# A change to a kernel

A Trainium2 kernel in raw Bass. Each change is traced through the code before it is run; then its result is given, and at the end why.

## The inputs

From the reference program:

~~~python
D_MODEL = 2048
BATCH = 1
SEQ = 512
DEPTH = 1
DEC_BATCH = 8
DEC_SEQ = 8
PAST_LEN = 4096
PAGE_SIZE = 128
N_META = 16
MIX_W = D_MODEL
RET_HEADS = 4
RET_DK = (MIX_W // 2) // RET_HEADS
RET_DV = (MIX_W // 2) // RET_HEADS
RET_CHUNK = 128
RET_THETA = 10000.0
SWA_HD = 64
SWA_HEADS = (MIX_W // 2) // SWA_HD
SWA_KV_HEADS = 2
SWA_GROUP = SWA_HEADS // SWA_KV_HEADS
WINDOW = 128
BUF_LEN = min(WINDOW, PAST_LEN)
ROPE_THETA = 500000.0
ROT_DIM = SWA_HD // 4
FFN_HIDDEN = -(-8 * D_MODEL // (3 * 256)) * 256
ALPHA = (2.0 * DEPTH) ** 0.25
BETA = (8.0 * DEPTH) ** -0.25
LN_EPS = 1e-5
NEG_INF = -1e30
PROJ_SIZES = (RET_HEADS * RET_DK, RET_HEADS * RET_DK, RET_HEADS * RET_DV, RET_HEADS * RET_DV,
              SWA_HEADS * SWA_HD, SWA_KV_HEADS * SWA_HD, SWA_KV_HEADS * SWA_HD)
PROJ_W = sum(PROJ_SIZES)
kernel_name = "hymba_retention_swa_sink_deepnorm_step"
_drawn_inputs = setup_inputs
def setup_inputs(seed: int = 0) -> dict:
    key = jax.random.key(seed)
    ks = jax.random.split(key, 20)
    f32 = jnp.float32
    nrm = lambda k, shape, s: jax.random.normal(k, shape, f32) * s
    return {
        "x_prompt": nrm(ks[0], (BATCH, SEQ, D_MODEL), 1.0),
        "x_sample": nrm(ks[1], (DEC_BATCH, DEC_SEQ, D_MODEL), 1.0),
        "state_ret": nrm(ks[2], (DEPTH, DEC_BATCH, RET_HEADS, RET_DK, RET_DV), 0.5),
        "cache_swa_k": nrm(ks[3], (DEPTH, DEC_BATCH, BUF_LEN, SWA_KV_HEADS, SWA_HD), 1.0),
        "cache_swa_v": nrm(ks[4], (DEPTH, DEC_BATCH, BUF_LEN, SWA_KV_HEADS, SWA_HD), 1.0),
        "meta_tokens": nrm(ks[5], (N_META, D_MODEL), 1.0),
        "ln_emb_g": 1.0 + nrm(ks[6], (D_MODEL,), 0.02),
        "ln_emb_b": nrm(ks[7], (D_MODEL,), 0.02),
        "w_in": nrm(ks[8], (DEPTH, D_MODEL, PROJ_W), D_MODEL ** -0.5),
        "w_out": nrm(ks[9], (DEPTH, MIX_W, D_MODEL), BETA * MIX_W ** -0.5),
        "swa_sinks": nrm(ks[10], (DEPTH, SWA_HEADS), 0.5),
        "ln_mix_g": 1.0 + nrm(ks[11], (DEPTH, D_MODEL), 0.02),
        "ln_mix_b": nrm(ks[12], (DEPTH, D_MODEL), 0.02),
        "w_ffn_gate": nrm(ks[13], (DEPTH, D_MODEL, FFN_HIDDEN), D_MODEL ** -0.5),
        "w_ffn_up": nrm(ks[14], (DEPTH, D_MODEL, FFN_HIDDEN), D_MODEL ** -0.5),
        "w_ffn_down": nrm(ks[15], (DEPTH, FFN_HIDDEN, D_MODEL), BETA * FFN_HIDDEN ** -0.5),
        "ln_ffn_g": 1.0 + nrm(ks[16], (DEPTH, D_MODEL), 0.02),
        "ln_ffn_b": nrm(ks[17], (DEPTH, D_MODEL), 0.02),
    }
def setup_inputs(seed=0):
    import zlib
    import numpy as np
    out = dict(_drawn_inputs(seed))
    spreads = {}
    factors = {'swa_sinks': 8.0,
     'ln_mix_g': 2.794,
     'ln_mix_b': 2.792,
     'ln_ffn_g': 2.906,
     'ln_ffn_b': 2.826}
    for name, (base, spread) in spreads.items():
        noise = np.random.default_rng([zlib.crc32(name.encode()), seed]).standard_normal(out[name].shape)
        drawn = base * np.exp(spread * noise) if base else spread * noise
        out[name] = __import__('jax').numpy.asarray(drawn.astype(out[name].dtype))
    for name, factor in factors.items():
        out[name] = (out[name] * factor).astype(out[name].dtype)
    return out
~~~

## The kernel

This version passes the check below. Parts that the changes do not touch are left out, as marked.

~~~python
from contextlib import ExitStack, contextmanager
import numpy as np
import concourse.bass as bass
from concourse import mybir
F32 = mybir.dt.float32
F32R = mybir.dt.float32r
ALU = mybir.AluOpType
ACT = mybir.ActivationFunctionType
AX_X = mybir.AxisListType.X
P = 128
D = 2048
SEQ, N_META = 512, 16
DEC_B, DEC_T = 8, 8
PAST = 4096
HEADS, DK = 4, 256
HD, WINDOW, ROT = 64, 128, 16
# ... lines 17 to 19 left out
TP = N_META + SEQ
TS = DEC_B * DEC_T
T = TP + TS
NT = T // 2
KT = D // P
KP = 4
SLOTS = 4
# ... lines 27 to 30 left out
RET_BLOCKS = 8
# ... lines 32 to 43 left out
def shape_constants():
# ... lines 45 to 49 left out
    half = ROT // 2
# ... lines 51 to 91 left out
    pc = np.arange(P)[None, :]
# ... lines 93 to 101 left out
class Count:
    def __init__(self, eng, sem):
        self.eng, self.sem, self.base, self.n = eng, sem, 0, 0
    def link(self, ins, met=None):
        self.n += 1
        ins.then_inc(self.sem, 1)
# ... lines 108 to 119 left out
def hymba_step_kernel(nc, I, O):
    with ExitStack() as ctx:
# ... lines 122 to 136 left out
        xh, xl = at("xh", [P, KT, T], R0, F32R), at("xl", [P, KT, T], R1, F32R)
# ... lines 138 to 146 left out
        wh = at("wh", [P, SLOTS, KP, P], R4 + SLOTS * PIECE, F32R)
        wl = at("wl", [P, SLOTS, KP, P], R4 + 2 * SLOTS * PIECE, F32R)
        keep = Area(R4 + 3 * SLOTS * PIECE, END)
        ident = keep("ident", [P, P])
# ... lines 151 to 197 left out
        lg = sa("lg", [P, 2, 2, 2 * P])
# ... lines 199 to 222 left out
        G = ctx.enter_context(nc.psum_tensor("G", [P, 2, 2, 512], F32))
        A = ctx.enter_context(nc.psum_tensor("A", [P, 4, 512], F32))
        def gt(par):
            return G[:, par, :, 0:NT]
# ... lines 227 to 236 left out
        s_hi, s_lo, s_pe = sem("s_hi"), sem("s_lo"), sem("s_pe")
        g_free = [sem(f"g_free{i}") for i in range(2)]
# ... lines 239 to 250 left out
        s_l, s_lgx, s_negm, s_exp, s_pn, s_tr, s_pt, s_pv, s_smh, s_sml, s_qs = (sem(n) for n in ("s_l", "s_lgx", "s_negm", "s_exp", "s_pn", "s_tr", "s_pt", "s_pv", "s_smh", "s_sml", "s_qs"))
# ... lines 252 to 259 left out
        B_SWA = RET_BLOCKS * HEADS
        B_OUT = B_SWA + 10
        B_FFN = B_OUT + KT
        GU, DN = 2 * KP, KT // KP
# ... lines 264 to 266 left out
        U_IN = KT // 2
        U_OUT = U_IN + B_OUT // 2
        U_OUT2 = U_OUT + KT // 2
        U_FFN = U_OUT2 + KT // 2
        U_LOOP = U_FFN + KP
        U_LAST = U_LOOP + LOOPS * 2 * (KP + KT // 2)
# ... lines 273 to 289 left out
        def _(sp_):
            def pieces(b, src, col):
                for q in range(SLOTS):
                    wait_apart(sp_, s_lo, b * 4 + (q + 1), s_lo, 4)
                    sp_.dma_start(raw[:, q], src[q * 512:(q + 1) * 512, bass.ds(col, P)].rearrange(
                        "(k p) n -> p k n", p=P)).then_inc(raw_in[q], 16)
            def down(b, g, rb):
                for q in range(SLOTS):
                    sp_.wait_ge(s_lo, b * 4 + (q + 1))
                    sp_.dma_start(raw[:, q], w_down[bass.ds(g * 512, 512), bass.ds(rb * 512 + q * P, P)].rearrange(
                        "(k p) n -> p k n", p=P)).then_inc(raw_in[q], 16)
            def out_pieces(b, i, half):
                for q in range(SLOTS):
                    wait_apart(sp_, s_lo, b * 4 + (q + 1), s_lo, 4)
                    r0 = half * (D // 2) + q % 2 * 512
                    sp_.dma_start(raw[:, q], w_out[r0:r0 + 512, bass.ds(i * 256 + q // 2 * P, P)].rearrange(
                        "(k p) n -> p k n", p=P)).then_inc(raw_in[q], 16)
            def gate_up(b0, g, m0=0):
                with sp_.Fori(m0, KP) as m:
# ... lines 309 to 316 left out
            pieces(B_SWA, w_in, SK_COL)
            pieces(B_SWA + 1, w_in, SV_COL)
            with sp_.Fori(0, 8) as j:
                pieces(j + (B_SWA + 2), w_in, j * P + SQ_COL)
            for half in range(2):
                with sp_.Fori(0, KT // 2) as i:
                    out_pieces(i + (B_OUT + half * (KT // 2)), i, half)
            for p in range(2 * SLOTS):
                sp_.wait_ge(s_lo, B_FFN * 4 + (p + 1))
# ... lines 326 to 329 left out
                b0 = i * (2 * (GU + DN)) + B_LOOP
                gate_up(b0, i * 2 + 1)
                downs(b0 + GU, i * 2)
                gate_up(b0 + GU + DN, i * 2 + 2)
                downs(b0 + 2 * GU + DN, i * 2 + 1)
# ... lines 335 to 353 stand in the diff
            def down(b, gs, use, then=None):
                for q in range(SLOTS):
                    pe.wait_ge(s_lo, b * 4 + (q + 5))
                    pe.wait_ge(g_free[q % 2], use + q // 2)
                    for k in range(KP):
                        for w, x, one in ((wh, fh, k == 0), (wh, fl, False), (wl, fh, False)):
                            for n in range(2):
                                mm = pe.matmul(G[:, q % 2, n, 0:NT], w[:, q, k, :], x[:, gs, k, n * NT:(n + 1) * NT],
                                               start=one, stop=(k == KP - 1 and w is wl))
# ... lines 363 to 379 stand in the diff
                if k >= 2:
                    pe.wait_ge(g_free[k % 2], k // 2)
                for c, n in enumerate(IN_TILES):
                    if k == 0:
                        pe.wait_ge(s_xn, c + 1)
                    half, col = (c // 3, c % 3 * 128)
                    tr = pe.transpose(G[:, k % 2, half, col:col + n], xin[0:n, c, k * P:(k + 1) * P], ident[0:n, 0:n])
                tr.then_inc(s_xtr, 1)
            def part_a(h, c):
# ... lines 389 to 394 left out
                for i, x in enumerate((k_rot, k_rot, v_raw, v_raw)):
                    tr = pe.transpose(A[0:n, 0, i * P:(i + 1) * P], x[:, i % 2, t0:t0 + n], ident[:, :])
                tr.then_inc(s_kvT, 1)
# ... lines 398 to 405 left out
                for k in range(2):
                    mm = pe.matmul(A[0:n, 1, 0:n], k_rot[:, k, t0:t0 + n], q_rot[:, k, t0:t0 + n],
                                   start=(k == 0), stop=(k == 1))
                mm.then_inc(s_sc, 1)
            def part_b(h, c):
# ... lines 411 to 420 left out
                for k in range(2):
                    mm = pe.matmul(A[:, 3, k * DK:(k + 1) * DK], kd[0:n, c % 2, k * P:(k + 1) * P], vt[0:n, c % 2, :],
                                   start=True, stop=True)
                mm.then_inc(s_stp, 1)
            def part_c(h, c, bank=1):
# ... lines 426 to 431 left out
                for e in range(2):
                    tr = pe.transpose(A[:, bank, e * P:e * P + n], yn[0:n, e * P:(e + 1) * P], ident[0:n, 0:n])
                tr.then_inc(s_yT, 1)
            def sample_out(h):
# ... lines 436 to 442 left out
                for b in range(DEC_B):
                    for e in range(2):
                        for k in range(2):
                            c0 = e * TS + b * DEC_T
                            mm = pe.matmul(A[:, 2, c0:c0 + DEC_T], states[:, b, k, e * P:(e + 1) * P],
                                           q_rot[:, k, TP + b * DEC_T:TP + (b + 1) * DEC_T],
                                           start=False, stop=(b == DEC_B - 1 and e == 1 and k == 1), skip_group_check=True)
                mm.then_inc(s_xsp, 1)
            def sample_turn(h):
                wait_apart(pe, s_xs, h + 1)
                wait_apart(pe, s_yTe, h * NCH + SMP)
                for e in range(2):
                    tr = pe.transpose(A[0:TS, 1, e * P:(e + 1) * P], xs[:, e, :], ident[:, :])
                tr.then_inc(s_out, 1)
            def sample_state(h, b):
# ... lines 458 to 463 left out
                for k in range(2):
                    mm = pe.matmul(A[:, bank, k * DK:(k + 1) * DK], kb[0:TS, b % 2, k * P:(k + 1) * P], vt_s[0:TS, :],
                                   start=True, stop=True)
                mm.then_inc(s_sbp, 1)
# ... lines 468 to 478 left out
            def values_keys_queries(h, last=None):
                for z in range(6):
                    for q in range(SLOTS):
                        piece(h * RET_BLOCKS + z, q, z % 2, h * 4 + (U_IN + z // 2), xh, xl, first=(last is None and z == 0))
                        if last is not None:
                            sample_step(last, 4 * z + q)
            def prompt(h):
                for t in range(8):
                    z = 6 + t // 4
                    piece(h * RET_BLOCKS + z, t % 4, z % 2, h * 4 + (U_IN + 3), xh, xl)
# ... lines 489 to 499 left out
            for i in range(SAMPLE_STEPS):
                b = B_SWA + i // 4
                piece(b, i % 4, b % 2, U_IN + b // 2, xh, xl)
                sample_step(HEADS - 1, i)
            def swap(src, bank):
                for n in range(2):
# ... lines 506 to 531 stand in the diff
                k0, k1 = max(0, 128 * (n - 1)), min(TP, 128 * (n + 1))
                c0 = 128 if n == 0 else 0
                if j * 5 + n:
                    pe.wait_ge(s_lgx, j * 5 + n)
                for i in range(2):
                    mm = pe.matmul(A[0:w, 2 + i, c0:c0 + k1 - k0],
                                   z_rot[i * HD:(i + 1) * HD, t0:t0 + w], k2[i * HD:(i + 1) * HD, kv, k0:k1],
                                   start=True, stop=True)
                mm.then_inc(s_l, 1)
            def turn_probs(j, n):
                w = min(128, TP - 128 * n)
                pe.wait_ge(s_pn, j * 5 + n + 1)
                if j * 5 + n:
                    pe.wait_ge(s_pt, j * 5 + n)
                for kt in range(1 if n == 0 else 0, 2):
# ... lines 547 to 553 stand in the diff
                w = min(128, TP - 128 * n)
                pe.wait_ge(s_pt, j * 5 + n + 1)
                if j * 5 + n:
                    pe.wait_ge(s_sml, j * 5 + n)
                kts = range(1 if n == 0 else 0, 2)
                for i in range(2):
                    for kt in kts:
                        kw = 16 if (n == 4 and kt == 1) else 128
# ... lines 562 to 602 stand in the diff
                    pe.wait_ge(s_kTe, b)
                else:
                    pe.wait_ge(s_sml, 40)
                pe.transpose(A[:, 0, 0:P], kc[:, b % CACHE_SLOTS, :], ident[:, :]).then_inc(s_kT, 1)
            def cache_logits(b):
                pe.wait_ge(s_kTe, b + 1)
# ... lines 609 to 612 left out
                for kv in range(2):
# ... lines 614 to 616 left out
                    mm = pe.matmul(A[r, 1, P:P + TS], q_b, k2[r, kv, TP:T], start=True, stop=True)
                mm.then_inc(s_cl, 1)
            def cache_probs(b):
# ... lines 620 to 622 left out
                pe.transpose(A[:, 2, 0:P], ls[:, b % 2, 0:P], ident[:, :])
                pe.transpose(A[0:TS, 2, P:2 * P], ls[:, b % 2, P:P + TS], ident[:, :]).then_inc(s_ctr, 1)
            def cache_weigh(b):
                pe.wait_ge(s_cpt, b + 1)
                for kv in range(2):
                    r = slice(kv * HD, (kv + 1) * HD)
                    o = A[r, 3, b * TS:(b + 1) * TS]
                    pe.matmul(o, vc[:, b % CACHE_SLOTS, r], ptc[:, b % 2, r], start=(b == 0), stop=False,
                              skip_group_check=True)
# ... lines 632 to 640 stand in the diff
                    cache_logits(b)
                if b:
                    cache_probs(b - 1)
                if third_piece(b):
                    ret_out_piece(next(ret_pieces))
                if b:
                    cache_weigh(b - 1)
            for p in ret_pieces:
                ret_out_piece(p)
            def column_sums(x, bank=0):
                for n in range(2):
                    mm = pe.matmul(A[:, bank + n, 0:NT], ones[:, :], x[:, n * NT:(n + 1) * NT], start=True, stop=True)
                return mm
            pe.wait_ge(s_oml, 1)
            for q in range(SLOTS):
                out_piece(B_OUT + KT // 2, q, U_OUT2, 1)
# ... lines 657 to 659 left out
            with pe.Fori(1, KT // 2) as i:
                for q in range(SLOTS):
                    out_piece(i + (B_OUT + KT // 2), q, i + U_OUT2, 1)
# ... lines 663 to 667 left out
            def gate_up(b0, u0, m0=0):
                with pe.Fori(m0, KP) as m:
# ... lines 670 to 675 left out
            for p in range(2 * SLOTS):
                pe.wait_ge(s_lo, B_FFN * 4 + (p + 5))
                if p < 2:
                    pe.wait_ge(g_free[p], U_FFN)
                pe.wait_ge(s_hl, KP * (p // 2) + KP)
                for k in range(KP):
                    kk = KP * (p // 2) + k
                    for w, x, one in ((wh, hh, kk == 0), (wh, hl, False), (wl, hh, False)):
                        for n in range(2):
                            mm = pe.matmul(G[:, p % 2, n, 0:NT], w[:, p % SLOTS, k, :], x[:, kk, n * NT:(n + 1) * NT],
                                           start=one, stop=(kk == KT - 1 and w is wl))
                mm.then_inc(s_pe, 1)
            gate_up(B_FFN, U_FFN, 1)
            with pe.Fori(0, LOOPS) as i:
                b0 = i * (2 * (GU + DN)) + B_LOOP
                u0 = i * (2 * (KP + KT // 2)) + U_LOOP
                gate_up(b0, u0)
                downs(b0 + GU, u0 + KP, 0, i * 8 + 4)
                gate_up(b0 + GU + DN, u0 + KP + 8)
                downs(b0 + 2 * GU + DN, u0 + 2 * KP + 8, 1, i * 8 + 8)
            pe.wait_ge(s_fl, KP * GROUPS)
            def turn_out(rb_, tts=range(len(TT))):
                for par in range(2):
                    pe.wait_ge(g_free[par], U_LAST + 2 * rb_ + 2)
                for tt in tts:
# ... lines 701 to 704 left out
                    for q in range(4):
                        tr = pe.transpose(A[0:n, e % 4, q * P:(q + 1) * P], yb[:, rb_ * 4 + q, t0:t0 + n], ident[:, :])
                    tr.then_inc(s_otr, 1)
# ... lines 708 to 712 left out
        def _(act):
            c = Count(act, act_c)
            def hi(b, q, free=True):
                act.wait_ge(raw_in[q], b * 16 + 16)
                if free:
                    act.wait_ge(s_pe, b * 4 + (q - 3))
                act.copy(wh[:, q], raw[:, q]).then_inc(s_hi, 1)
            def his(b, qs_):
                for q in qs_:
                    hi(b, q)
# ... lines 723 to 732 left out
            for q in range(SLOTS):
                hi(0, q, free=False)
            act.wait_ge(s_vecT, 1)
            act.copy(vec[:, :, :], A[:, 0, 0:4 * KT].rearrange("p (n k) -> p n k", n=4)).then_inc(s_vec, 1)
            for k in range(KT):
                act.wait_ge(g_free[k % 2], k // 2 + 1)
                act.copy(xh[:, k, :], xf[:, k % XF_SLOTS, :]).then_inc(s_xh, 1)
            def copy_tile(b, par, dst):
                act.wait_ge(s_pe, b * 4 + 4)
                return act.copy(halves(dst), gt(par))
# ... lines 743 to 767 left out
            def values_keys_queries(h, last=None):
                for z in range(6):
                    b = h * RET_BLOCKS + z
                    for q in range(SLOTS):
                        if q == 3:
# ... lines 773 to 776 left out
                            copy_tile(b, z % 2, dst).then_inc(g_free[z % 2], 1)
                        hi(b + 1, q)
                        if last is not None:
                            sample_step(last, 4 * z + q)
            def prompt(h):
                act.wait_ge(s_hc, h * 16 + 16)
                for t in range(8):
                    b = h * RET_BLOCKS + 6 + t // 4
                    hi(b + 1, t % 4)
                    if t % 4 == 3:
                        act.wait_ge(s_pe, b * 4 + 4)
                        act.activation(halves(gate[:, t // 4, :]), gt(t // 4), ACT.Silu).then_inc(g_free[t // 4], 1)
# ... lines 789 to 797 left out
            for i in range(SAMPLE_STEPS):
                b = B_SWA + i // 4
                if i in (3, 7):
                    copy_tile(b, b % 2, (z_raw if i == 3 else sv_raw)[:, :]).then_inc(g_free[b % 2], 1)
                hi(b + 1, i % 4)
                sample_step(HEADS - 1, i)
# ... lines 804 to 832 stand in the diff
                w = min(128, TP - 128 * n)
                act.wait_ge(s_tr, j * 5 + n + 1)
                if 0 < n < 4:
                    ins = act.copy(pt[:, :, :, :], A[:, 0, :].rearrange("p (k i q) -> p k i q", k=2, i=2))
                elif n == 0:
                    ins = act.copy(pt[:, 1, :, :], A[:, 0, 2 * P:].rearrange("p (i q) -> p i q", i=2))
                else:
                    v = A[:, 0, :].rearrange("p (k i q) -> p k i q", k=2, i=2)
                    act.copy(pt[:, 0, :, 0:w], v[:, 0, :, 0:w])
                    ins = act.copy(pt[0:16, 1, :, 0:w], v[0:16, 1, :, 0:w])
                ins.then_inc(s_pt, 1)
            def mix_hi(j, n):
                w = min(128, TP - 128 * n)
                act.wait_ge(s_pv, j * 5 + n + 1)
                act.copy(mh[:, 8 + j, 128 * n:128 * n + w], A[:, 1, 0:w]).then_inc(s_smh, 1)
            act.wait_ge(s_st_out, 16 * DEC_B * HEADS)
            for j in range(8):
# ... lines 850 to 876 stand in the diff
                act.activation(ls[:, b % 2, :], ls[:, b % 2, :], ACT.Exp, bias=small[:, s0:s0 + 1],
                               accum_out=small[:, s0 + 2:s0 + 3])
                act.activation(small[:, s0 + 3:s0 + 4], small[:, s0 + 1:s0 + 2], ACT.Exp).then_inc(s_cexp, 1)
# ... lines 880 to 887 stand in the diff
                        act.wait_ge(s_sml, 40)
                    act.copy(kct[:, b % 2, :], A[:, 0, 0:P]).then_inc(s_kTe, 1)
                    ret_hi(next(ret_pieces))
                if b:
                    act.wait_ge(s_ctr, b)
# ... lines 893 to 896 left out
                if third_piece(b):
                    ret_hi(next(ret_pieces))
# ... lines 899 to 901 left out
            for p in ret_pieces:
                ret_hi(p)
            act.wait_ge(s_osm, 64)
            act.copy(mh[:, 8:16, TP:T], osm[:, :, :]).then_inc(s_omh, 1)
            def square(r, par, done):
                act.wait_ge(g_free[par], done)
                if not isinstance(r, int) or r >= 2:
                    act.wait_ge(s_accq, r - 1)
                act.activation(ln_t[:, par, :], yb[:, r, :] if isinstance(r, int) else
                               yb[:, bass.ds(r, 1), :].rearrange("p o t -> p (o t)"), ACT.Square).then_inc(s_sq, 1)
            b = B_OUT + KT // 2
            his(b + 1, range(3))
            square(0, 0, U_OUT2 + 1)
            hi(b + 1, 3)
            with act.Fori(1, KT // 2) as i:
                hi(i + (b + 1), 0)
                square(i * 2 - 1, 1, i + U_OUT2)
                hi(i + (b + 1), 1)
                hi(i + (b + 1), 2)
                square(i * 2, 0, i + (U_OUT2 + 1))
                hi(i + (b + 1), 3)
            square(KT - 1, 1, U_FFN)
            def first_hi(p):
                hi(B_FFN + 1 + p // 4, p % 4)
# ... lines 926 to 938 left out
            def gate_up(b0, gs, u0, m0=0):
                with act.Fori(m0, KP) as m:
                    b = m * 2 + b0
                    his(b + 1, range(3))
                    act.wait_ge(s_pe, b * 4 + 4)
                    act.activation(halves(sg[:, :]), gt(0), ACT.Silu).then_inc(g_free[0], 1)
                    hi(b + 1, 3)
                    his(b + 2, range(3))
                    act.wait_ge(g_free[1], m + (u0 + 1))
                    act.copy(fh[:, gs, bass.ds(m, 1), :], fu[:, :].rearrange("p (o t) -> p o t", o=1)).then_inc(s_fh, 1)
                    hi(b + 2, 3)
# ... lines 950 to 952 left out
            act.wait_ge(s_pe, B_FFN * 4 + 7)
            act.activation(halves(sg[:, :]), gt(0), ACT.Silu).then_inc(g_free[0], 1)
            act.wait_ge(g_free[1], U_FFN + 1)
            act.copy(fh[:, 0, 0, :], fu[:, :]).then_inc(s_fh, 1)
            hi(B_FFN + 2, 3)
            gate_up(B_FFN, 0, U_FFN, 1)
            with act.Fori(0, LOOPS) as i:
                b0 = i * (2 * (GU + DN)) + B_LOOP
                u0 = i * (2 * (KP + KT // 2)) + U_LOOP
                gate_up(b0, 1, u0)
                downs(b0 + GU)
                gate_up(b0 + GU + DN, 0, u0 + KP + 8)
# ... lines 965 to 971 left out
            for rb_ in range(DN):
                for q, tts in enumerate(((), (0, 1), (2, 3), (4,))):
                    if rb_ < DN - 1:
                        hi(B_LAST + rb_ + 1, q)
# ... lines 976 to 982 left out
        def _(dve):
            c = Count(dve, dve_c)
            def lo(b, q):
                dve.wait_ge(s_hi, b * 4 + (q + 1))
                dve.tensor_tensor(wl[:, q], raw[:, q], f32(wh[:, q]), ALU.subtract).then_inc(s_lo, 1)
            def los(b, qs_):
                for q in qs_:
                    lo(b, q)
            dve.memset(small[:, 159:160], 0.0).then_inc(s_lo, 4)
# ... lines 992 to 997 left out
            for i, n in enumerate(IN_TILES):
                dve.wait_ge(x_in[i], 32 if i == 4 else 16)
                for k in range(4):
                    ins = dve.bn_stats(small[0:n, 6 * k:6 * k + 6], xin[0:n, i, 512 * k:512 * (k + 1)])
                    if k == 0 and i:
                        in_scale(i - 1)
                c.link(ins)
# ... lines 1005 to 1007 left out
            los(0, range(4))
            dve.wait_ge(s_vec, 1)
            for k in range(KT):
# ... lines 1011 to 1014 left out
                for dst, src in ((x[:, 16:400], G[:, k % 2, 0, 0:384]), (x[:, 400:T], G[:, k % 2, 1, 0:192]),
                                 (x[:, 0:16], G[:, k % 2, 1, 192:208])):
                    ins = dve.tensor_scalar(dst, src, vec[:, 0, k:k + 1], vec[:, 1, k:k + 1], ALU.mult, ALU.add)
                ins.then_inc(g_free[k % 2], 1)
            def rope(x, out, count):
                for par in range(2):
                    dve.wait_ge(g_free[par], count)
# ... lines 1022 to 1072 left out
            def sample_step(h, i):
# ... lines 1074 to 1083 left out
                elif i == 3 + DEC_B:
                    turned(h, SMP, bank=2)
                    dve.wait_ge(s_yTe, h * NCH + NCH)
                    for par in range(2):
                        dve.wait_ge(g_free[par], h * 4 + (U_IN + 4))
# ... lines 1089 to 1093 left out
            def values_keys_queries(h, last=None):
                for z in range(6):
                    b = h * RET_BLOCKS + z
                    for q in range(SLOTS):
                        lo(b + 1, q)
                        if last is not None:
                            sample_step(last, 4 * z + q)
                    if z in (3, 5):
                        rope(kq_raw, k_rot if z == 3 else q_rot, h * 4 + (U_IN + (2 if z == 3 else 3)))
            def prompt(h):
                dve.wait_ge(s_hc, h * 16 + 16)
                for t in range(8):
                    lo(h * RET_BLOCKS + (7 + t // 4), t % 4)
# ... lines 1107 to 1119 left out
            for i in range(SAMPLE_STEPS):
                lo(B_SWA + i // 4 + 1, i % 4)
                sample_step(HEADS - 1, i)
            sample_step(HEADS - 1, SAMPLE_STEPS)
            def rotate(count, sem_, val):
                dve.wait_ge(sem_, val)
                dve.tensor_tensor(halves(z_tmp[:, :]), A[:, 0:2, 0:NT], halves(swa_rot[:, 1, :]), ALU.mult)
# ... lines 1127 to 1139 stand in the diff
                                         op0=ALU.mult, op1=ALU.add).then_inc(s_lgx, 1)
                dve.wait_ge(s_lgx, j * 5 + n + 1)
                c.link(dve.tensor_reduce(small[0:w, s0:s0 + 2], l, AX_X, ALU.max))
                c.link(dve.tensor_tensor(small[0:w, s0:s0 + 2], small[0:w, s0:s0 + 2], sinks[0:w, 2 * j:2 * j + 2], ALU.max))
                c.link(dve.tensor_tensor(small[0:w, s0 + 2:s0 + 4], sinks[0:w, 2 * j:2 * j + 2], small[0:w, s0:s0 + 2],
                                         ALU.subtract))
                dve.tensor_scalar(small[0:w, s0:s0 + 2], small[0:w, s0:s0 + 2], -1.0, None, ALU.mult).then_inc(s_negm, 1)
# ... lines 1147 to 1158 stand in the diff
                w = min(128, TP - 128 * n)
                dve.wait_ge(s_smh, j * 5 + n + 1)
                dve.tensor_tensor(ml[:, 8 + j, 128 * n:128 * n + w], A[:, 1, 0:w], f32(mh[:, 8 + j, 128 * n:128 * n + w]),
                                  ALU.subtract).then_inc(s_sml, 1)
            def residual(p):
                if p % 2:
                    r = p // 2
                    dve.wait_ge(s_pe, B_OUT * 4 + (p + 1))
                    c.link(dve.tensor_tensor(yb[:, r, :], f32(xh[:, r, :]), f32(xl[:, r, :]), ALU.add))
                    dve.scalar_tensor_tensor(out=halves(yb[:, r, :]), in0=halves(yb[:, r, :]), scalar=ALPHA, in1=gt(r % 2),
                                             op0=ALU.mult, op1=ALU.add).then_inc(g_free[r % 2], 1)
            def ret_lo(p):
                lo(B_OUT + 1 + p // 4, p % 4)
                residual(p)
            dve.wait_ge(s_st_out, 16 * DEC_B * HEADS)
            for j in range(8):
                b = B_SWA + 5 + j
                def l_(q):
                    lo(b, q)
                    if j >= 6:
# ... lines 1179 to 1204 stand in the diff
                dve.scalar_tensor_tensor(out=ls[:, b % 2, 0:P], in0=A[:, 1, 0:P], scalar=HD ** -0.5, in1=mask_c[:, :],
                                         op0=ALU.mult, op1=ALU.add)
                dve.scalar_tensor_tensor(out=ls[:, b % 2, P:P + TS], in0=A[:, 1, P:P + TS], scalar=HD ** -0.5,
                                         in1=mask_n[:, b, :], op0=ALU.mult, op1=ALU.add).then_inc(s_clx, 1)
                dve.wait_ge(s_clx, b + 1)
                c.link(dve.tensor_reduce(small[:, s0:s0 + 1], ls[:, b % 2, :], AX_X, ALU.max))
                c.link(dve.tensor_tensor(small[:, s0:s0 + 1], small[:, s0:s0 + 1], sink_s[:, :], ALU.max))
                c.link(dve.tensor_tensor(small[:, s0 + 1:s0 + 2], sink_s[:, :], small[:, s0:s0 + 1], ALU.subtract))
                dve.tensor_scalar(small[:, s0:s0 + 1], small[:, s0:s0 + 1], -1.0, None, ALU.mult).then_inc(s_cneg, 1)
            def cache_soft_b(b):
                s0 = 60 + 8 * (b % 2)
                dve.wait_ge(s_cexp, b + 1)
                c.link(dve.tensor_tensor(small[:, s0 + 2:s0 + 3], small[:, s0 + 2:s0 + 3], small[:, s0 + 3:s0 + 4], ALU.add))
# ... lines 1218 to 1226 stand in the diff
                    cache_soft_b(b)
                if third_piece(b):
                    ret_lo(next(ret_pieces))
            for p in ret_pieces:
                ret_lo(p)
# ... lines 1232 to 1237 left out
            def complete(b, q, r):
                dve.wait_ge(s_sub, r + 1)
                dve.wait_ge(s_pe, b * 4 + (q + 1))
                y = yb[:, bass.ds(r, 1), :].rearrange("p o (h t) -> p (o h) t", h=2)
                dve.tensor_tensor(y, y, gt(q // 2), ALU.add).then_inc(g_free[q // 2], 1)
            b = B_OUT + KT // 2
            lo(b + 1, 0)
            dve.wait_ge(s_shp, 1)
            dve.tensor_scalar(halves(shift[:, :]), A[:, 0:2, 0:NT], float(KT), None, ALU.mult).then_inc(s_shift, 1)
            lo(b + 1, 1)
            complete(b, 1, 0)
            lo(b + 1, 2)
            lo(b + 1, 3)
            complete(b, 3, 1)
            with dve.Fori(1, KT // 2) as i:
                for q in range(SLOTS):
                    lo(i + (b + 1), q)
# ... lines 1255 to 1264 left out
            def first_lo(p):
                lo(B_FFN + 1 + p // 4, p % 4)
# ... lines 1267 to 1281 left out
            def gate_up(b0, gs, u0, m0, first=0):
                with dve.Fori(first, KP) as m:
                    b = m * 2 + b0
                    los(b + 1, range(4))
                    los(b + 2, range(3))
                    dve.wait_ge(g_free[0], m + (u0 + 1))
                    dve.wait_ge(s_pe, b * 4 + 8)
                    dve.tensor_tensor(halves(fu[:, :]), gt(1), halves(sg[:, :]), ALU.mult).then_inc(g_free[1], 1)
                    lo(b + 2, 3)
# ... lines 1291 to 1293 left out
            def add(b, q, r):
                dve.wait_ge(s_pe, b * 4 + (q + 1))
                y = yb[:, r, :].rearrange("p o (h t) -> p (o h) t", h=2)
                return dve.tensor_tensor(y, y, gt(q % 2), ALU.add)
            def downs(b0):
                with dve.Fori(0, DN) as rb_:
                    b = rb_ + b0
                    for q in range(SLOTS):
                        add(b, q, bass.ds(rb_ * 4 + q, 1)).then_inc(g_free[q % 2], 1)
                        lo(b + 1, q)
            dve.wait_ge(s_yba, KT)
            dve.wait_ge(g_free[0], U_FFN + 1)
            dve.wait_ge(s_pe, B_FFN * 4 + 8)
            dve.tensor_tensor(halves(fu[:, :]), gt(1), halves(sg[:, :]), ALU.mult).then_inc(g_free[1], 1)
            lo(B_FFN + 2, 3)
# ... lines 1309 to 1311 left out
            with dve.Fori(0, LOOPS) as i:
                b0 = i * (2 * (GU + DN)) + B_LOOP
                u0 = i * (2 * (KP + KT // 2)) + U_LOOP
                gate_up(b0, 1, u0, i * 8 + 4)
                downs(b0 + GU)
                gate_up(b0 + GU + DN, 0, u0 + KP + 8, i * 8 + 8)
                downs(b0 + 2 * GU + DN)
            def out_stats(rb_, tts=range(len(TT))):
                for tt in tts:
                    n = TT[tt][1]
                    dve.wait_ge(s_ote, rb_ * 5 + tt + 1)
                    ins = dve.bn_stats(ostats[0:n, tt, 6 * rb_:6 * rb_ + 6], yo[0:n, tt, rb_ * 512:(rb_ + 1) * 512])
                return ins
            for rb_ in range(DN):
                for q, tts in enumerate(((), (0,), (1, 2), (3, 4))):
                    add(B_LAST + rb_, q, slice(rb_ * 4 + q, rb_ * 4 + q + 1)).then_inc(g_free[q % 2], 1)
                    if rb_ < DN - 1:
                        lo(B_LAST + rb_ + 1, q)
# ... lines 1330 to 1345 left out
        def _(pool):
            c = Count(pool, pool_c)
            pool.dma_start(ident[:, :], I["c_ident"]).then_inc(s_const, 16)
# ... lines 1349 to 1351 left out
            for k in range(KT):
                pool.wait_ge(s_xh, k + 1)
                pool.tensor_tensor(xl[:, k, :], xf[:, k % XF_SLOTS, :], f32(xh[:, k, :]), ALU.subtract).then_inc(s_xl, 1)
            pool.wait_ge(s_xl, KT)
            pool.dma_start(ret_rot[:, :, :], I["c_ret_rot"]).then_inc(s_rot_in, 16)
            def rope(x, out, count):
                for par in range(2):
                    pool.wait_ge(g_free[par], count)
# ... lines 1360 to 1382 left out
            def ropes(h):
                rope(kq_raw, k_rot, h * 4 + (U_IN + 2))
                rope(kq_raw, q_rot, h * 4 + (U_IN + 3))
# ... lines 1386 to 1432 left out
            pool.wait_ge(s_sml, 40)
# ... lines 1434 to 1448 left out
            def sums(i, par, r, ahead):
                pool.wait_ge(g_free[par], i + (U_OUT2 + 1))
# ... lines 1451 to 1456 left out
                pool.tensor_tensor(acc_q[:, :], acc_q[:, :], ln_t[:, par, :], ALU.add).then_inc(s_accq, 1)
# ... lines 1458 to 1474 left out
            pool.wait_ge(s_pe, 4 * B_LAST)
# ... lines 1476 to 1490 left out
def kernel(**inputs):
# ... lines 1492 to 1496 left out
    ins = {n: nc.dram_tensor(f"in_{n}", a.shape, F32, kind="ExternalInput").ap() for n, a in arrays.items()}
# ... lines 1498 to 1501 left out
~~~

## The check

Each version is built for the chip and then run in the instruction-level simulator with its race detector on. The run must end, and the outputs must be finite and agree with the reference within bounds. A version can fail by a data race, a semaphore race, a deadlock, NaN or inf, wrong values, a read of memory that it has not written, or a refusal by the build. The simulator fills memory that was never written with NaN and refuses most reads of bytes that still belong to an earlier tile.

## Change 1, to the kernel above

~~~diff
--- before.py
+++ after.py
@@ -335,19 +335,21 @@
             downs(B_LAST, GROUPS - 1)
         @block.tensor
         def _(pe):
-            def piece(b, q, par, use, hi, lo, first=False):
-                pe.wait_ge(s_lo, b * 4 + (q + 5))
-                if q == 0:
-                    pe.wait_ge(g_free[par], use)
+            def piece(b, q, par, use, hi, lo, first=False, ks=(0, KP)):
+                if ks[0] == 0:
+                    pe.wait_ge(s_lo, b * 4 + (q + 5))
+                    if q == 0:
+                        pe.wait_ge(g_free[par], use)
                 if first:
                     pe.wait_ge(s_xl, 4 * q + 4)
-                for k in range(KP):
+                for k in range(*ks):
                     kk = KP * q + k
                     for w, x, one in ((wh, hi, kk == 0), (wh, lo, False), (wl, hi, False)):
                         for n in range(2):
                             mm = pe.matmul(G[:, par, n, 0:NT], w[:, q, k, :], x[:, kk, n * NT:(n + 1) * NT],
                                            start=one, stop=(kk == KT - 1 and w is wl))
-                mm.then_inc(s_pe, 1)
+                if ks[1] == KP:
+                    mm.then_inc(s_pe, 1)
             def tile(b, par, use, hi, lo, **kw):
                 for q in range(SLOTS):
                     piece(b, q, par, use, hi, lo, **kw)
@@ -363,17 +365,19 @@
                     mm.then_inc(s_pe, 1)
                     if then:
                         then[q]()
-            def out_piece(b, q, use, half):
-                pe.wait_ge(s_lo, b * 4 + (q + 5))
-                if q % 2 == 0:
-                    pe.wait_ge(g_free[q // 2], use)
-                for k in range(KP):
+            def out_piece(b, q, use, half, ks=(0, KP)):
+                if ks[0] == 0:
+                    pe.wait_ge(s_lo, b * 4 + (q + 5))
+                    if q % 2 == 0:
+                        pe.wait_ge(g_free[q // 2], use)
+                for k in range(*ks):
                     kk = half * (KT // 2) + q % 2 * KP + k
                     for w, x, one in ((wh, mh, q % 2 == 0 and k == 0), (wh, ml, False), (wl, mh, False)):
                         for n in range(2):
                             mm = pe.matmul(G[:, q // 2, n, 0:NT], w[:, q, k, :], x[:, kk, n * NT:(n + 1) * NT],
                                            start=one, stop=(q % 2 == 1 and k == KP - 1 and w is wl))
-                mm.then_inc(s_pe, 1)
+                if ks[1] == KP:
+                    mm.then_inc(s_pe, 1)
             pe.wait_ge(s_const, 16 * 5)
             pe.transpose(A[:, 0, 0:4 * KT], vec_rows[:, :], ident[0:4 * KT, 0:4 * KT]).then_inc(s_vecT, 1)
             for k in range(KT):
@@ -506,26 +510,26 @@
                     mm = pe.matmul(A[:, bank + n, 0:NT], perm[:, src, :], (z_raw if src == 0 else z_rot)[:, n * NT:(n + 1) * NT],
                                    start=True, stop=True)
                 return mm
+            piece(B_SWA + 3, 0, 1, U_IN + B_SWA // 2 + 1, xh, xl)
             pe.wait_ge(s_swc, 16 * 4)
             pe.wait_ge(g_free[0], U_IN + B_SWA // 2 + 1)
             pe.wait_ge(s_ret, HEADS)
             swap(0, 0).then_inc(s_ev, 1)
-            piece(B_SWA + 3, 0, 1, U_IN + B_SWA // 2 + 1, xh, xl)
+            piece(B_SWA + 3, 1, 1, 0, xh, xl)
             pe.wait_ge(g_free[1], U_IN + B_SWA // 2 + 1)
             for n in range(6):
                 t0, w = (128 * n, min(128, TP - 128 * n)) if n < 5 else (TP, TS)
                 tr = pe.transpose(A[0:w, 2 + n // 4, (n % 4) * P:(n % 4 + 1) * P], sv_raw[:, t0:t0 + w], ident[:, :])
             tr.then_inc(s_ev, 1)
-            piece(B_SWA + 3, 1, 1, 0, xh, xl)
+            piece(B_SWA + 3, 2, 1, 0, xh, xl)
             pe.wait_ge(s_rot, 1)
             swap(1, 0).then_inc(s_ev, 1)
             pe.wait_ge(s_evd, 1)
             pe.transpose(A[:, 2, 0:P], z_rot[:, TP - P:TP], ident[:, :])
             pe.transpose(A[0:TS, 2, P:2 * P], z_rot[:, TP:T], ident[:, :]).then_inc(s_ev, 1)
-            piece(B_SWA + 3, 2, 1, 0, xh, xl)
+            piece(B_SWA + 3, 3, 1, 0, xh, xl)
             pe.wait_ge(s_evd, 2)
             swap(2, 0).then_inc(s_ev, 1)
-            piece(B_SWA + 3, 3, 1, 0, xh, xl)
             def logits(j, n):
                 kv = j // 4
                 t0, w = 128 * n, min(128, TP - 128 * n)
@@ -547,7 +551,7 @@
                     kw = 16 if (n == 4 and kt == 1) else 128
                     for i in range(2):
                         c = (kt * 2 + i) * P
-                        tr = pe.transpose(A[0:kw, 0, c:c + w], lg[0:w, n % 2, i, kt * P:kt * P + kw], ident[0:w, 0:w])
+                        tr = pe.transpose(A[0:kw, 0, c:c + w], lg[0:w, (j + n) % 2, i, kt * P:kt * P + kw], ident[0:w, 0:w])
                 tr.then_inc(s_tr, 1)
             def weigh(j, n):
                 kv = j // 4
@@ -562,41 +566,55 @@
                         mm = pe.matmul(A[i * HD:(i + 1) * HD, 1, 0:w], v_tok[0:kw, n - 1 + kt, kv * HD:(kv + 1) * HD],
                                        pt[0:kw, kt, i, 0:w], start=(kt == kts[0]), stop=(kt == 1))
                 mm.then_inc(s_pv, 1)
-            def ret_out_piece(p):
-                out_piece(B_OUT + p // 4, p % 4, U_OUT + p // 4, 0)
+            def ret_out_piece(p, ks=(0, KP)):
+                out_piece(B_OUT + p // 4, p % 4, U_OUT + p // 4, 0, ks)
             for j in range(8):
-                def pc(q):
+                def half_piece(i):
+                    ks = (0, KP // 2) if i % 2 == 0 else (KP // 2, KP)
                     if j < 6:
-                        piece(B_SWA + 4 + j, q, j % 2, U_IN + (B_SWA + 4 + j) // 2, xh, xl)
+                        piece(B_SWA + 4 + j, i // 2, j % 2, U_IN + (B_SWA + 4 + j) // 2, xh, xl, ks=ks)
                     else:
-                        ret_out_piece(4 * (j - 6) + q)
+                        ret_out_piece(4 * (j - 6) + i // 2, ks)
+                half_piece(0)
+                if j:
+                    weigh(j - 1, 3)
+                half_piece(1)
                 pe.wait_ge(g_free[j % 2], U_IN + (B_SWA + 2 + j) // 2 + 1)
                 if j:
-                    pe.wait_ge(s_pt, j * 5)
-                    pe.wait_ge(s_sml, j * 5)
+                    pe.wait_ge(s_pt, j * 5 - 1)
+                    pe.wait_ge(s_sml, j * 5 - 1)
                 else:
                     pe.wait_ge(s_evd, 4)
                 swap(0, 0).then_inc(s_sw, 1)
-                pc(0)
+                half_piece(2)
                 pe.wait_ge(s_rot, 2 + j)
+                if j:
+                    turn_probs(j - 1, 4)
                 logits(j, 0)
+                if j:
+                    weigh(j - 1, 4)
+                half_piece(3)
                 logits(j, 1)
-                pc(1)
+                half_piece(4)
                 turn_probs(j, 0)
                 logits(j, 2)
-                pc(2)
                 weigh(j, 0)
+                half_piece(5)
                 turn_probs(j, 1)
                 logits(j, 3)
-                pc(3)
+                half_piece(6)
                 weigh(j, 1)
                 turn_probs(j, 2)
                 logits(j, 4)
+                half_piece(7)
                 weigh(j, 2)
                 turn_probs(j, 3)
-                weigh(j, 3)
-                turn_probs(j, 4)
-                weigh(j, 4)
+            ret_pieces = iter(range(8, 4 * (KT // 2)))
+            ret_out_piece(next(ret_pieces))
+            weigh(7, 3)
+            turn_probs(7, 4)
+            ret_out_piece(next(ret_pieces))
+            weigh(7, 4)
             def cache_turn(b):
                 pe.wait_ge(c_k[b % CACHE_SLOTS], 32 * (b // CACHE_SLOTS + 1))
                 if b:
@@ -632,9 +650,9 @@
                     mm = pe.matmul(o, v_tok[0:TS, 5, r], ptn[:, b % 2, r], start=False, stop=(b == DEC_B - 1),
                                    skip_group_check=True)
                 mm.then_inc(s_cpv, 1)
-            ret_pieces = iter(range(8, 4 * (KT // 2)))
             for b in range(DEC_B + 1):
-                ret_out_piece(next(ret_pieces))
+                if b:
+                    ret_out_piece(next(ret_pieces))
                 if b < DEC_B:
                     cache_turn(b)
                     ret_out_piece(next(ret_pieces))
@@ -804,29 +822,29 @@
             sample_step(HEADS - 1, SAMPLE_STEPS)
             b = B_SWA + 3
             hi(b + 1, 0)
+            hi(b + 1, 1)
             act.wait_ge(s_ev, 2)
             act.copy(v_tok[:, 0:4, :], A[:, 2, :].rearrange("p (n d) -> p n d", n=4))
             act.copy(v_tok[0:16, 4, :], A[0:16, 3, 0:P])
             act.copy(v_tok[0:TS, 5, :], A[0:TS, 3, P:2 * P]).then_inc(s_evd, 1)
-            hi(b + 1, 1)
             act.wait_ge(s_rot, 1)
             copy_tile(b - 1, 0, z_raw[:, :]).then_inc(g_free[0], 1)
+            hi(b + 1, 2)
             act.wait_ge(s_ev, 3)
             act.copy(halves(k2[:, 0, :]), A[:, 0:2, 0:NT]).then_inc(s_evd, 1)
             act.wait_ge(s_ev, 4)
             act.copy(k_tok[:, 0, :], A[:, 2, 0:P])
             act.copy(k_tok[0:TS, 1, :], A[0:TS, 2, P:2 * P]).then_inc(s_evd, 1)
-            hi(b + 1, 2)
+            hi(b + 1, 3)
             act.wait_ge(s_ev, 5)
             act.copy(halves(k2[:, 1, :]), A[:, 0:2, 0:NT]).then_inc(s_evd, 1)
-            hi(b + 1, 3)
             def exps(j, n):
                 w = min(128, TP - 128 * n)
                 c0, c1 = (128, 256) if n == 0 else (0, 144 if n == 4 else 256)
-                s0 = 40 + 8 * (n % 2)
+                s0 = 40 + 8 * ((j + n) % 2)
                 act.wait_ge(s_negm, j * 5 + n + 1)
                 for i in range(2):
-                    act.activation(lg[0:w, n % 2, i, c0:c1], lg[0:w, n % 2, i, c0:c1], ACT.Exp,
+                    act.activation(lg[0:w, (j + n) % 2, i, c0:c1], lg[0:w, (j + n) % 2, i, c0:c1], ACT.Exp,
                                    bias=small[0:w, s0 + i:s0 + i + 1], accum_out=small[0:w, s0 + 4 + i:s0 + 5 + i])
                 act.activation(small[0:w, s0 + 6:s0 + 8], small[0:w, s0 + 2:s0 + 4], ACT.Exp).then_inc(s_exp, 1)
             def keep_probs(j, n):
@@ -850,27 +868,29 @@
                 b = B_SWA + 3 + j
                 def h_(q):
                     hi(b + 2, q)
+                if j:
+                    mix_hi(j - 1, 3)
                 h_(0)
+                if j:
+                    keep_probs(j - 1, 4)
+                    mix_hi(j - 1, 4)
                 exps(j, 0)
-                h_(1)
                 if j < 7:
                     copy_tile(b, (j + 1) % 2, z_raw[:, :]).then_inc(g_free[(j + 1) % 2], 1)
+                h_(1)
+                keep_probs(j, 0)
                 exps(j, 1)
-                keep_probs(j, 0)
+                mix_hi(j, 0)
                 h_(2)
                 exps(j, 2)
-                mix_hi(j, 0)
                 keep_probs(j, 1)
+                mix_hi(j, 1)
+                exps(j, 3)
+                keep_probs(j, 2)
                 h_(3)
-                exps(j, 3)
-                mix_hi(j, 1)
-                keep_probs(j, 2)
-                exps(j, 4)
                 mix_hi(j, 2)
                 keep_probs(j, 3)
-                mix_hi(j, 3)
-                keep_probs(j, 4)
-                mix_hi(j, 4)
+                exps(j, 4)
             def cache_exp(b):
                 s0 = 60 + 8 * (b % 2)
                 act.wait_ge(s_cneg, b + 1)
@@ -880,8 +900,14 @@
             ret_pieces = iter(range(8, 4 * (KT // 2)))
             def ret_hi(p):
                 hi(B_OUT + 1 + p // 4, p % 4)
+            ret_hi(next(ret_pieces))
+            mix_hi(7, 3)
+            keep_probs(7, 4)
+            ret_hi(next(ret_pieces))
+            mix_hi(7, 4)
             for b in range(DEC_B + 1):
-                ret_hi(next(ret_pieces))
+                if b:
+                    ret_hi(next(ret_pieces))
                 if b < DEC_B:
                     act.wait_ge(s_kT, b + 1)
                     if b == 0:
@@ -1127,13 +1153,14 @@
                 c.link(dve.tensor_tensor(z_rot[:, :], z_raw[:, :], swa_rot[:, 0, :], ALU.mult))
                 dve.tensor_tensor(z_rot[:, :], z_rot[:, :], z_tmp[:, :], ALU.add).then_inc(s_rot, 1)
             dve.wait_ge(s_swc, 16 * 4)
+            lo(B_SWA + 4, 0)
             rotate(1, s_ev, 1)
-            los(B_SWA + 4, range(4))
+            los(B_SWA + 4, range(1, 4))
             def soft_a(j, n):
                 w = min(128, TP - 128 * n)
                 c0, c1 = (128, 256) if n == 0 else (0, 144 if n == 4 else 256)
-                s0 = 40 + 8 * (n % 2)
-                l = lg[0:w, n % 2, :, c0:c1]
+                s0 = 40 + 8 * ((j + n) % 2)
+                l = lg[0:w, (j + n) % 2, :, c0:c1]
                 dve.wait_ge(s_l, j * 5 + n + 1)
                 dve.scalar_tensor_tensor(out=l, in0=A[0:w, 2:4, c0:c1],
                                          scalar=HD ** -0.5, in1=mask_p[0:w, None, c0:c1].to_broadcast([w, 2, c1 - c0]),
@@ -1147,12 +1174,12 @@
             def soft_b(j, n):
                 w = min(128, TP - 128 * n)
                 c0, c1 = (128, 256) if n == 0 else (0, 144 if n == 4 else 256)
-                s0 = 40 + 8 * (n % 2)
+                s0 = 40 + 8 * ((j + n) % 2)
                 dve.wait_ge(s_exp, j * 5 + n + 1)
                 c.link(dve.tensor_tensor(small[0:w, s0 + 4:s0 + 6], small[0:w, s0 + 4:s0 + 6], small[0:w, s0 + 6:s0 + 8], ALU.add))
                 c.link(dve.reciprocal(small[0:w, s0 + 4:s0 + 6], small[0:w, s0 + 4:s0 + 6]))
                 for i in range(2):
-                    ins = dve.tensor_scalar(lg[0:w, n % 2, i, c0:c1], lg[0:w, n % 2, i, c0:c1],
+                    ins = dve.tensor_scalar(lg[0:w, (j + n) % 2, i, c0:c1], lg[0:w, (j + n) % 2, i, c0:c1],
                                             small[0:w, s0 + 4 + i:s0 + 5 + i], None, ALU.mult)
                 ins.then_inc(s_pn, 1)
             def mix_lo(j, n):
@@ -1179,26 +1206,28 @@
                         residual(4 * (j - 6) + q)
                 if j:
                     dve.wait_ge(s_qs, 32 * j)
+                if j:
+                    mix_lo(j - 1, 3)
+                l_(0)
                 rotate(2 + j, s_sw, 1 + j)
-                l_(0)
                 soft_a(j, 0)
-                soft_a(j, 1)
+                if j:
+                    mix_lo(j - 1, 4)
                 soft_b(j, 0)
                 l_(1)
+                soft_a(j, 1)
                 soft_b(j, 1)
+                mix_lo(j, 0)
                 soft_a(j, 2)
                 l_(2)
-                mix_lo(j, 0)
                 soft_b(j, 2)
                 soft_a(j, 3)
-                l_(3)
                 mix_lo(j, 1)
                 soft_b(j, 3)
                 soft_a(j, 4)
+                l_(3)
                 mix_lo(j, 2)
                 soft_b(j, 4)
-                mix_lo(j, 3)
-                mix_lo(j, 4)
             def cache_soft_a(b):
                 s0 = 60 + 8 * (b % 2)
                 dve.wait_ge(s_cl, b + 1)
@@ -1218,9 +1247,14 @@
                 c.link(dve.reciprocal(small[:, s0 + 2:s0 + 3], small[:, s0 + 2:s0 + 3]))
                 dve.tensor_scalar(ls[:, b % 2, :], ls[:, b % 2, :], small[:, s0 + 2:s0 + 3], None, ALU.mult).then_inc(s_cpn, 1)
             ret_pieces = iter(range(8, 4 * (KT // 2)))
+            ret_lo(next(ret_pieces))
+            mix_lo(7, 3)
+            ret_lo(next(ret_pieces))
+            mix_lo(7, 4)
             dve.wait_ge(s_cm, 16 * 3)
             for b in range(DEC_B + 1):
-                ret_lo(next(ret_pieces))
+                if b:
+                    ret_lo(next(ret_pieces))
                 if b < DEC_B:
                     ret_lo(next(ret_pieces))
                     cache_soft_a(b)
~~~

### Trace

1. Hunks in order.
 - PE `piece` and `out_piece` gain `ks`: waits only when `ks[0] == 0`, `s_pe` increment only when `ks[1] == KP`.
 - PE prologue: tile B_SWA+3 pieces move one place earlier around the swaps (G par 1, A banks 0-3, `s_ev`).
 - `turn_probs`, `exps`, `soft_a`, `soft_b`: `lg` and `small` parity become `(j + n) % 2`.
 - PE j loop: half pieces; `weigh(j-1,3)`, `turn_probs(j-1,4)`, `weigh(j-1,4)` carried into trip j; swap waits drop to `j * 5 - 1`; a tail for j=7.
 - `ret_pieces` on PE, ACT and DVE: two pieces taken before the cache loop, none at the top of b=0.
 - ACT and DVE: prologue, j loop and tail reordered to match.

2. Half pieces. With KP=4, trips i=2q and 2q+1 run k 0..1 and 2..3 of slot q. `start=one` occurs only at kk=0 and the only stop at the last k. Intervening matmuls write A, while the piece accumulates in G banks, so no other `start` clears its bits. `s_pe` rises once, after the second half, so `hi`'s wait `b * 4 + (q - 3)` still means slot q is fully consumed. Counts are unchanged.

3. Prologue, B_SWA=32. PE now issues piece(35,0) first. It needs lo(35,0), which the sample loop supplies, and `g_free[1]` at U_IN+17, from the tile-33 copy at i=7. ACT's hi(36,0) needs that piece, and DVE's lo(36,0), now ahead of `rotate(1)`, needs that hi. Swap(0), which rotate awaits, comes after piece(35,0) and waits on nothing from these. ACT's hi(36,1) needs piece(35,1), ahead of the sv transposes; hi(36,2) needs piece(35,2), ahead of swap(1); hi(36,3) needs piece(35,3), ahead of swap(2) and blocked by nothing ACT does later. No cycle. The z_raw overwrite still follows `act.wait_ge(s_rot, 1)`.

4. Is the swap at trip j safe in banks 0 and 1 with the weaker waits? At j=1 it waits `s_pt` >= 4 and `s_sml` >= 4. That is keep_probs(0,3) out of bank 0 and mix_lo(0,3) out of bank 1. turn_probs(0,4) has not been issued, so nothing later sits there. After `s_rot` >= 3 rotate has read both banks; only then does turn_probs(0,4) write bank 0, and weigh(0,4) bank 1 with `s_sml` >= 4. At j=7 the numbers are 34, the same relation. These increments land after the reads, so the banks are free.

5. z_rot and z_raw. Rotate at trip j rewrites z_rot after `s_sw` >= 1+j; that swap follows logits(j-1,4) on PE, and the Trainium skill's tensor page says MATMULs start and complete in program order. copy_tile into z_raw follows exps(j,0), whose `s_negm` comes after rotate. Both close.

6. lg parity. (j-1,3) has parity j, shared with (j,0); (j-1,4) has parity j+1, shared with (j,1). PE order is turn(j-1,3) | turn(j-1,4), logits(j,0) | logits(j,1), turn(j,0), logits(j,2), turn(j,1), logits(j,3), turn(j,2), logits(j,4). Every turn of the buffer's former block precedes the logits whose `s_l` lets soft_a overwrite it. The old `n % 2` would have put (j-1,4) and (j,0) in one buffer; the new index parts them. `small` 40..55 follows the same parity; soft_b of the previous user precedes soft_a on DVE, and ACT's accumulators come after `s_negm`.

7. The single `pt`. keep_probs(n) writes it after turn(n). PE issues weigh(n-1) before turn(n) each time, including weigh(j-1,3) before turn(j-1,4), and weigh(j-1,4) before turn(j,0). So `s_tr` covers the reads. Bank 0 reuse is held by turn's own `s_pt` wait; bank 1 reuse by weigh's `s_sml` wait.

8. Deadlock, middle trip j.
 - PE half 0 uses lo done in trip j-1; weigh(j-1,3) needs keep(j-1,3) and mix_lo(j-1,2), both before the end of trip j-1.
 - ACT mix_hi(3), then h_(0), which needs half 1. DVE mix_lo(3), then l_(0), then rotate. PE's swap needs mix_lo(3) only.
 - logits(j,0) does not wait for mix_hi(4). weigh(j-1,4) needs keep(j-1,4), which ACT reaches after h_(0).
 - DVE soft_a(0), mix_lo(4), soft_b(0); ACT mix_hi(4), exps(0): consistent.
 - ACT keep(0) precedes exps(1). keep(0) needs turn(0), which needs soft_b(0) and logits(1), not exps(1).
 - DVE mix_lo(0) precedes soft_a(2). weigh(0) needs keep(0) and logits(2), which needs soft_a(1) only.
 - mix_lo(1) precedes soft_b(3). weigh(1) follows logits(3), which needs soft_a(2).
 - DVE l_(3) precedes mix_lo(2). h_(3) needs half 7, after logits(4), which needs soft_a(3).
 - ACT keep(3) precedes exps(4), and turn(3) needs soft_b(3). No loop.

9. Trips 6 and 7 with B_OUT=42. l_(1) runs residual(1), needing p=1, finished by half 3, before logits(6,1). l_(3) runs residual(3), needing half 7; after it PE waits on earlier DVE work, on ACT's keep_probs or on the following mix steps. g_free[1] is incremented by ACT (tile 41) and then by DVE residual(3), but piece p=2 waits `g_free[1]` >= U_OUT first, so the two increments are ordered. No semaphore race.

10. Tail. p=8 needs lo(44,0) from trip 7 and residual(5), also in trip 7. ACT: ret_hi(8), mix_hi(7,3), keep(7,4), ret_hi(9), mix_hi(7,4). DVE: ret_lo(8), mix_lo(7,3), ret_lo(9) with residual(9), mix_lo(7,4). p=9 comes before weigh(7,4) on PE, so residual(9) is met and then `s_sml` reaches 40. cache_turn(0) waits for 40 before touching bank 0.

11. Does the iterator run out? It holds 24. The loop took 9+8+thirds; now it takes 2+8+8+thirds, one more. `third_piece` is left out; seven trues would exhaust it, six or fewer would not. The trailing `for p in ret_pieces` implies leftovers were expected, though the printed lines do not fix the number. All three engines consume in the same order, and piece p needs only lo(p-4) and, for even p, residual(p-3). A uniform shift adds no cycle.

12. Hidden issuers: `s_qs` and the `c_k` gating are left out. DVE's `s_qs` wait keeps its place at the top of each trip, ahead of rotate.

13. Weighing. The riskiest access is the early swap over banks 0 and 1 with block 4 of the previous head outstanding; `pe.wait_ge(s_rot, 2 + j)` ahead of `turn_probs(j - 1, 4)` closes it, and `(j + n) % 2` closes the buffer side. Remaining doubt is the unseen `third_piece`. The forecast is a pass.

Verdict before the run: it passes the check (chance of passing: 86 in 100).

### Result

The version passed the check.

## Why change 1 passed

A near version failed with a data race:

~~~text
RaceCondition: Single-core race (core 0)
WRITE(pt_106) without proper synchronization with prior op READ(pt_106) which is PE instruction #4173, but this WRITE is only synchronized with PE instructions through #4171.
Prior Instruction I-3995 :  PE Matmult out=[dt.float32@A_set+512:[[2048, 64], [1, 128]]] in=[dt.float32@pt_106_set+256:[[512, 128], [1, 128]], dt.float32@v_tok_96_set+256:[[768, 128], [1, 64]]] start_tensor_calc=False stop_tensor_calc=True tile_size=(128, 64) tile_position=(0, 0) 
Current Instruction I-8685 : ACT TensorCopy wait:S[s_tr]>=4 out=[dt.float32@pt_106_set:[[512, 128], [1, 512]]] in=[dt.float32@A_set:[[2048, 128], [1, 512]]]  update:S[s_pt]++1
~~~

From that version to this one (the hunks that bear on the fault; 8 others are left out):

~~~diff
--- before.py
+++ after.py
@@ -606,8 +608,9 @@
                 logits(j, 4)
                 half_piece(7)
+                weigh(j, 2)
                 turn_probs(j, 3)
-                weigh(j, 2)
-                weigh(j, 3)
             ret_pieces = iter(range(8, 4 * (KT // 2)))
+            ret_out_piece(next(ret_pieces))
+            weigh(7, 3)
             turn_probs(7, 4)
             ret_out_piece(next(ret_pieces))
@@ -880,12 +885,11 @@
                 exps(j, 2)
                 keep_probs(j, 1)
+                mix_hi(j, 1)
                 exps(j, 3)
-                mix_hi(j, 1)
                 keep_probs(j, 2)
                 h_(3)
+                mix_hi(j, 2)
                 keep_probs(j, 3)
-                mix_hi(j, 2)
                 exps(j, 4)
-                mix_hi(j, 3)
             def cache_exp(b):
                 s0 = 60 + 8 * (b % 2)
~~~

`pt` has one buffer, so `keep_probs` for block n may write it only after `weigh` for block n-1 has read it. ACT's write waits on `s_tr`, raised by the last transpose of `turn_probs(j, n)`. Of PE's own work, that increment vouches only for what came earlier, which the Trainium skill's tensor engine page backs: MATMULs start and complete in program order. The deciding rule thus comes from the code: ACT must know `weigh` of the previous block complete before the write, for example because that `weigh` stands ahead of the turn, or because a wait on its `s_pv` stands ahead of the write.

The passing version has both. PE issues `weigh(j, 2)` before `turn_probs(j, 3)`, and ACT runs `mix_hi(j, 2)`, which waits for `s_pv`, before `keep_probs(j, 3)`.

The near version had both pairs the other way round. Its message fits: the ACT copy with `wait:S[s_tr]>=4` is `keep_probs(0, 3)`. The matmul reading `pt_106_set+256` and `v_tok_96_set+256` is `weigh(0, 2)` at kt = 1, i = 0. PE instruction #4173 lay beyond the synchronized #4171. Either reversal alone was not run.

Each other reuse of `pt` has the same pair of guards, for example `weigh(j - 1, 4)` before `turn_probs(j, 0)` and `mix_hi(j - 1, 4)` before `keep_probs(j, 0)`.

On a chip. No chip run of this version is shown, and a pass in the simulator leaves that open.

The trace in hindsight. Step 7 decided it: it ran the order `weigh(n-1)` before `turn(n)` each time, across the trip boundary too; the near version broke that order inside a trip, at `weigh(j, 2)` and `turn_probs(j, 3)`. Recounted: the swap waits of 4 and 34, the 17 and 18 pieces before thirds out of 24, and residual(5) for p = 8 all hold. Step 11 rested on the left-out `third_piece`; the pass settles that the iterator does not run out. Step 12 rested on the left-out `s_qs` and `c_k` lines, and the simulator reported nothing there. Step 13 named the early swap as the riskiest access, whereas the near failure was in `pt`, which step 7 had already closed.

To carry over. When reordering a software pipeline over a single buffer, check for each overwrite by a compute instruction that its engine knows the buffer's last read complete, for example because the semaphore it waits on is raised by a compute instruction (a matmul or transpose, not a nop or a DMA) or a drain issued after the buffer's last read by a compute instruction on the reading engine, or because a wait on that read stands before it. Include the blocks carried across loop trips.
